# A change to a kernel

A Trainium2 kernel in Tile for eight cores. Each change is traced through the code before it is run; then its result is given, and at the end why.

## The inputs

From the reference program:

~~~python
D_MODEL = 2048
BATCH = 1
SEQ = 256
DEPTH = 1
PLE_DIM = 256
EPS = 1e-6
SSM_WIDTH = D_MODEL // 2
SSM_GROUP = 16
SSM_GROUPS = SSM_WIDTH // SSM_GROUP
SSM_STATE = 64
DT_MIN = 1e-3
DT_MAX = 1e-1
N_HEADS = 8
N_KV_HEADS = 2
HEAD_DIM = 128
ATTN_WIDTH = N_HEADS * HEAD_DIM
Q_LORA_RANK = 512
IDX_HEADS = 16
IDX_DIM = 64
TOPK_MAX = 256
Q_BLOCK = 128
IN_SIZES = (SSM_WIDTH, SSM_WIDTH, Q_LORA_RANK, N_KV_HEADS * HEAD_DIM, N_KV_HEADS * HEAD_DIM,
            ATTN_WIDTH, IDX_DIM, IDX_HEADS, D_MODEL, D_MODEL)
IN_WIDTH = sum(IN_SIZES)
kernel_name = "hybrid_s5_dsa_gated_block"
~~~

## The kernel

This version passes the check below. Parts that the changes do not touch are left out, as marked.

~~~python
from concourse import mybir
import concourse.bass as bass
BF = mybir.dt.bfloat16
F32 = mybir.dt.float32
I32 = mybir.dt.int32
AF = mybir.ActivationFunctionType
OP = mybir.AluOpType
AX = mybir.AxisListType
ET = mybir.EngineType
EPS = 1e-6
MAGIC = 12582912.0
BIG = 1.0e30
MARK = -3.0e38
TWO_PI = 6.283185
G8 = [list(range(8))]
MESH = ("core_a", "core_b", "hbm")
def input_shard_spec():
    return {
        "x": (None, None, MESH),
        "a_re": (None, MESH, None),
        "a_im": (None, MESH, None),
        "log_dt": (None, MESH),
# ... lines 23 to 35 left out
    }
def kernel(tc, ins, outs):
    with tc.manual_schedule(engines={ET.PE, ET.Activation, ET.DVE, ET.Pool, ET.SP}):
        body(tc, ins, outs)
def body(tc, ins, outs):
    nc = tc.nc
    out = outs[0]
    V, S, P, T, Q = nc.vector, nc.scalar, nc.gpsimd, nc.tensor, nc.sync
    pid = nc.partition_id()
    group = {}
    def open_group(outs_, n):
        cm_ = tc.collective(replica_groups=G8, shared_outs=outs_, sems=n)
        cc = cm_.__enter__()
        group.update(cm=cm_, cc=cc, sems=list(cc.sems))
    def close_group():
        group["cm"].__exit__(None, None, None)
    def exchange(dst, src, **kw):
        cc, r = group["cc"], group["sems"].pop(0)
        inc = cc.remote_dma_broadcast_einops(dst, src, remote_sem=r, **kw)
        cc.wait_inc(r, inc, acquire=[dst])
    def allgather(dst, src):
        exchange(dst, src, repeat="R p f -> S p R f")
    def gate(dma, after):
        tc.add_manual_dep(dma.ins, after.ins.name,
                          mybir.DependencyInfo(mybir.DependencyClass.Sync, mybir.DependencyReason.DATA),
                          reason="dma order")
        return dma
    with tc.sbuf_pool(name="sb", bufs=1) as sb, tc.psum_pool(name="ps", bufs=6) as psp, \
            tc.psum_pool(name="pl", bufs=1) as psl:
        def ps(shape, dt=F32, name="ps"):
            return psp.tile(shape, dt, name=name, tag="ps")
        def sbt(shape, dt, name, tag=None):
            return sb.tile(shape, dt, name=name, tag=tag or name)
        winv = ins["w_in"][0].rearrange("(k p) n -> p k n", p=128)
        xs = sbt([128, 2, 256], BF, "xs")
        Q.dma_start(out=xs[:], in_=ins["x"][0].rearrange("(a p) f -> p a f", p=128))
# ... lines 72 to 74 left out
        S.dma_start(out=ldt[:], in_=ins["log_dt"][0].rearrange("(t g) -> t g", g=2))
        S.dma_start(out=prg[:], in_=ins["g_mix"][0].rearrange("(k p) -> k p", p=128))
        S.dma_start(out=pra[0:4, :], in_=ins["a_re"][0].rearrange("(t g) n -> t (g n)", g=2))
        S.dma_start(out=pra[4:8, :], in_=ins["a_im"][0].rearrange("(t g) n -> t (g n)", g=2))
        prq = sbt([4, 128], BF, "prq")
        S.dma_start(out=prq[:], in_=ins["g_q"][0].rearrange("(k p) -> k p", p=128))
        wq = sbt([128, 2, 8, 128], BF, "wq")
        wqv = ins["w_in"][0].rearrange("(r two p) n -> p two r n", two=2, p=128)
        for kk in range(2):
            for h in range(2):
                Q.dma_start(out=wq[:, kk, 4 * h:4 * h + 4, :], in_=wqv[:, kk, 4 * h:4 * h + 4, bass.ds(pid * 128 + 2048, 128)])
        brn = sbt([128, 2, 4, 16], BF, "brn")
        Q.dma_start(out=brn[:, 0], in_=ins["b_re"][0].rearrange("(t g) n c -> (g n) t c", g=2))
        Q.dma_start(out=brn[:, 1], in_=ins["b_im"][0].rearrange("(t g) n c -> (g n) t c", g=2))
        wk = sbt([128, 16, 80], BF, "wk")
        Q.dma_start(out=wk[:], in_=winv[:, :, 4096:4176])
        crn = sbt([128, 2, 64], BF, "crn")
        Q.dma_start(out=crn[:, 0], in_=ins["c_re"][0].rearrange("g c n -> (g c) n"))
        Q.dma_start(out=crn[:, 1], in_=ins["c_im"][0].rearrange("g c n -> (g c) n"))
        wuqi = sbt([128, 4, 128], BF, "wuqi")
        Q.dma_start(out=wuqi[:], in_=ins["w_uq_idx"][0].rearrange("(k p) n -> p k n", p=128)[:, :, bass.ds(pid * 128, 128)])
        wuq = sbt([128, 4, 128], BF, "wuq")
        Q.dma_start(out=wuq[:], in_=ins["w_uq"][0].rearrange("(k p) n -> p k n", p=128)[:, :, bass.ds(pid * 128, 128)])
        prb = sbt([8, 128], BF, "prb")
        V.memset(prb[:], 0.0)
        Q.dma_start(out=prb[4:5, 0:64], in_=ins["g_kidx"][0:1, :])
        Q.dma_start(out=prb[5:6, :], in_=ins["d_skip"][0:1, :])
        Q.dma_start(out=prb[6:8, :], in_=ins["g_ple"][0].rearrange("(k p) -> k p", p=128))
        xts = [sbt([128, 8, 256], BF, "xt0", "B"), sbt([128, 8, 256], BF, "xt1")]
        ssg = sbt([128, 8, 2], F32, "ssg")
        e1 = sbt([128, 8, 256], BF, "e1")
        e1l = sbt([128, 8, 256], BF, "e1l")
        kf = sbt([128, 8, 32], F32, "kf")
# ... lines 108 to 114 left out
        expo = sbt([128, 2], F32, "expo")
        V.memset(expo[:], -0.5)
        warm = sbt([128, 2], F32, "warm")
        S.activation(warm[:], expo[:], AF.Exp)
        onesf = sbt([128, 128], F32, "onesf")
        V.memset(onesf[:], 1.0)
        onesb = sbt([128, 512], BF, "onesb")
        idf = sbt([128, 128], F32, "idf")
        P.affine_select(out=idf[:], in_=onesf[:], pattern=[[-1, 128]], compare_op=OP.is_equal,
                        fill=0.0, base=0, channel_multiplier=1)
        V.memset(onesb[:], 1.0)
        idb = sbt([128, 128], BF, "idb")
        V.tensor_copy(idb[:], idf[:])
        jv = sbt([128, 5, 4], F32, "jv")
# ... lines 129 to 131 left out
        bd = sbt([128, 2, 4, 4, 2, 16], BF, "bd")
        kd = sbt([128, 3, 128], BF, "kd")
        sel4 = sbt([128, 32], F32, "sel4")
# ... lines 135 to 141 left out
        P.affine_select(out=m01[:], in_=m01[:], pattern=[[1, 480]], compare_op=OP.is_gt,
                        fill=0.0, base=-224, channel_multiplier=-1)
        nc01 = sbt([32, 256], F32, "nc01")
# ... lines 145 to 147 left out
        par = sbt([128, 2], F32, "par")
        onec = sbt([128, 8], F32, "onec")
        V.tensor_reduce(onec[:].unsqueeze(2), idf[:].rearrange("p (a c) -> p a c", c=16), AX.X, OP.add)
        V.tensor_reduce(par[:].unsqueeze(2), onec[:].rearrange("p (t g) -> p g t", g=2), AX.X, OP.add)
        def junk(n):
            j_ps = ps([128, 512])
            for _ in range(n):
                T.matmul(j_ps[:], lhsT=onesb[:, 0:128], rhs=onesb[:], start=True, stop=True)
        def rsqrt_mean(dst, ssq, n, tmp):
            V.tensor_scalar(tmp, ssq, 1.0 / n, EPS, OP.mult, OP.add)
            P.tensor_tensor(dst, tmp, expo[:, 0:tmp.shape[1]], OP.pow)
        ssx = sbt([128, 2], F32, "ssx")
# ... lines 160 to 164 left out
        for kk in range(2):
# ... lines 166 to 172 left out
        gmix = sbt([128, 16], F32, "gmix")
        gm2 = gmix[:].rearrange("p (r two) -> p two r", two=2)
# ... lines 175 to 182 left out
        are, aim = gmc[:, 0:4], gmc[:, 4:8]
        dt_ = sbt([128, 4], F32, "dt_")
# ... lines 185 to 187 left out
        lam, th, kk4, thr, fr, nr, den, ta, tb4, dr, di = (t4[:, i] for i in range(11))
        tu = sbt([128, 276], F32, "tu")
        tr = sbt([128, 276], F32, "tr")
        ag = sbt([128, 276], F32, "ag")
        xh = sbt([128, 16, 256], BF, "xh")
        wqs = sbt([128, 2, 2, 8, 128], BF, "wqs", "wga")
        sn = sbt([128, 2, 276], F32, "sn")
        gall = sbt([128, 8], F32, "gall")
        V.memset(gall[:], 1.0)
        V.tensor_copy(gall[:, 0:4], gmc[:, 12:16])
        grole = sbt([128, 1], F32, "grole")
        V.tensor_copy(grole[:], gall[:, bass.ds(pid, 1)])
        for j in range(4):
            for r_ in range(4 * (j % 2), 4 * (j % 2) + 4):
                gk = gm2[:, j // 2, r_:r_ + 1]
                if r_ % 4 == 3:
                    V.tensor_scalar(wqs[:, 0, j // 2, r_, :], wq[:, j // 2, r_, :], gk, None, OP.mult)
                else:
                    S.activation(wqs[:, 0, j // 2, r_, :], wq[:, j // 2, r_, :], AF.Copy, scale=gk)
            if j == 0:
                S.activation(dt_[:], gmc[:, 8:12], AF.Exp)
                P.tensor_mul(lam, dt_[:], are)
                P.tensor_mul(lamj[:], jv[:], lam.unsqueeze(1).to_broadcast([128, 5, 4]))
                P.tensor_mul(th, dt_[:], aim)
                P.tensor_scalar(kk4, th, 0.15915494309189535, MAGIC, OP.mult, OP.add)
                P.tensor_scalar(kk4, kk4, MAGIC, None, OP.subtract)
                P.tensor_scalar(tb4, kk4, -6.28125, None, OP.mult)
                P.tensor_add(thr, th, tb4)
                P.tensor_scalar(tb4, kk4, -0.0019350051879882812, None, OP.mult)
                P.tensor_add(thr, thr, tb4)
                P.tensor_scalar(tb4, kk4, -3.019916050561733e-07, None, OP.mult)
                P.tensor_add(thr, thr, tb4)
                P.tensor_scalar(fr, thr, 0.15915494309189535, None, OP.mult)
                P.tensor_mul(tu[:, 0:20].rearrange("p (j t) -> p j t", j=5), jv[:], fr.unsqueeze(1).to_broadcast([128, 5, 4]))
                P.tensor_mul(tu[:, 20:276].rearrange("p (t k) -> p t k", t=4), iot[:].unsqueeze(1).to_broadcast([128, 4, 64]),
                             fr.unsqueeze(2).to_broadcast([128, 4, 64]))
                P.tensor_scalar(tr[:], tu[:], MAGIC, MAGIC, OP.add, OP.subtract)
                P.tensor_sub(ag[:], tr[:], tu[:])
                P.tensor_mul(den, are, are)
                P.tensor_mul(ta, aim, aim)
                P.tensor_add(den, den, ta)
# ... lines 229 to 236 left out
        q_ps = psl.tile([128, 256], F32, name="q_ps", tag="l")
        for kk in range(2):
            for r_ in range(8):
                for z in range(2):
                    T.matmul(q_ps[:], lhsT=wqs[:, z, kk, r_, :], rhs=xts[kk][:, r_, :],
                             start=(kk == 0 and r_ == 0 and z == 0), stop=(kk == 1 and r_ == 7 and z == 1))
        V.reciprocal(den, den)
        P.tensor_mul(dr, are, den)
        P.tensor_mul(di, aim, den)
        magt = sbt([128, 4, 64], F32, "magt")
        P.tensor_copy(magt[:], mg5[:, 4, :].unsqueeze(2).to_broadcast([128, 4, 64]))
        P.memset(magt[:, :, 0:1], 0.0)
        cd = sbt([128, 2, 2, 64], BF, "cd")
        cT = sbt([128, 3, 4, 32], F32, "cT")
        cT_ps = ps([128, 2, 128], BF)
        for g in range(2):
            P.tensor_scalar(cd[:, :, g, :], crn[:], par[:, g:g + 1], None, OP.mult)
        xof = sbt([128, 2, 8, 32], F32, "xof")
        xo = sbt([128, 2, 2, 8, 32], BF, "xo")
        for kk in range(2):
            V.tensor_mul(xof[:, kk], xts[kk][:, :, bass.ds(pid * 32, 32)], gm2[:, kk].unsqueeze(2).to_broadcast([128, 8, 32]))
        S.copy(xo[:, 0], xof[:])
        V.tensor_sub(xo[:, 1], xof[:], xo[:, 0])
        kfs = sbt([128, 32], F32, "kfs")
        V.memset(kfs[:], 0.0)
        e1s = sbt([128, 2, 256], BF, "e1s")
        V.tensor_scalar(e1s[:, 0, :], q_ps[:], grole[:], None, OP.mult)
        allgather(e1[:], e1s[:, 0, :])
        V.scalar_tensor_tensor(e1s[:, 1, :], q_ps[:], grole[:], e1s[:, 0, :], OP.mult, OP.subtract)
        allgather(e1l[:], e1s[:, 1, :])
        k_ps = ps([80, 32])
        for z in range(2):
            for k in range(16):
                T.matmul(k_ps[:], lhsT=wk[:, k, :], rhs=xo[:, z, k % 2, k // 2, :], start=(k == 0 and z == 0), stop=(k == 15 and z == 1))
        S.activation(sn[:, 1, :], ag[:], AF.Sin, scale=0.5 * TWO_PI)
        S.activation(sn[:, 0, :], ag[:], AF.Sin, scale=-TWO_PI)
        for k in range(8):
            V.tensor_scalar(xh[:, k, :], xts[k % 2][:, k // 2, :], gmix[:, k:k + 1], None, OP.mult)
        g_e1 = V.tensor_copy(kfs[0:80, :], k_ps[:])
        allgather(kf[:], kfs[:])
        pb_ps = ps([128, 8], BF)
        T.transpose(pb_ps[:], prb[:], idb[0:8, 0:8])
        pc = sbt([128, 8], F32, "pc")
        V.tensor_copy(pc[:], pb_ps[:])
        wu = sbt([128, 16, 128], BF, "wu")
        gate(Q.dma_start(out=wu[:], in_=winv[:, :, bass.ds(pid * 128, 128)]), g_e1)
        for i in range(2):
            T.transpose(cT_ps[:, i, :], cd[:, i].rearrange("p g n -> p (g n)"), idb[:])
        S.copy(cT[:, 0].rearrange("p t c -> p (t c)"), cT_ps[:, 0, :])
        S.activation(cT[:, 1:3].rearrange("p i t c -> p (i t c)"), cT_ps[:].rearrange("p i c -> p (i c)"), AF.Copy, scale=-1.0)
        junk(7)
        cn = sbt([128, 276], F32, "cn")
        pw = sbt([128, 2, 5, 4], F32, "pw")
        V.scalar_tensor_tensor(cn[:], sn[:, 1, :], -2.0, sn[:, 1, :], OP.mult, OP.mult)
        V.tensor_mul(pw[:, 1], mg5[:], sn[:, 0, 0:20].rearrange("p (j t) -> p j t", j=5))
        for k in range(8, 11):
            V.tensor_scalar(xh[:, k, :], xts[k % 2][:, k // 2, :], gmix[:, k:k + 1], None, OP.mult)
        V.scalar_tensor_tensor(pw[:, 0], cn[:, 0:20].rearrange("p (j t) -> p j t", j=5), 1.0, mg5[:], OP.add, OP.mult)
        tab = sbt([128, 2, 4, 64], BF, "tab")
        fre = sbt([128, 2, 4], F32, "fre")
        ai_ = pw[:, 1, 1, :]
        V.tensor_scalar(nr, pw[:, 0, 1, :], 1.0, None, OP.subtract)
        V.tensor_mul(ta, ai_, dr)
        V.tensor_mul(tb4, nr, di)
        V.tensor_sub(fre[:, 1], ta, tb4)
        V.tensor_mul(ta, nr, dr)
        V.tensor_mul(tb4, ai_, di)
        V.tensor_add(fre[:, 0], ta, tb4)
        for k in range(11, 16):
            V.tensor_scalar(xh[:, k, :], xts[k % 2][:, k // 2, :], gmix[:, k:k + 1], None, OP.mult)
        f0 = fre[:, 0].unsqueeze(2).to_broadcast([128, 4, 16])
        f1 = fre[:, 1].unsqueeze(2).to_broadcast([128, 4, 16])
        bb = sbt([128, 2, 4, 16], F32, "bb")
# ... lines 310 to 314 left out
        V.tensor_sub(bb[:, 0], bb[:, 0], bt[:, 0])
        V.tensor_add(bb[:, 1], bb[:, 1], bt[:, 1])
        rtmp = sbt([128, 2], F32, "rtmp")
        rst = sbt([128, 2], F32, "rst")
        bm = sbt([128, 4, 4, 4, 16], F32, "bm")
        def pwb(i, w):
            return pw[:, i, 0:4, :].unsqueeze(3).to_broadcast([128, 4, 4, w])
        def bbb(i):
            return bb[:, i].unsqueeze(1).to_broadcast([128, 4, 4, 16])
        cm = sbt([128, 4, 4, 4, 32], F32, "cm", "D")
        cv = sbt([128, 2, 4, 4, 32], BF, "cv")
        def ctb(i):
            return cT[:, i].unsqueeze(1).to_broadcast([128, 4, 4, 32])
        P.tensor_mul(cm[:, 0], pwb(0, 32), ctb(0))
        P.tensor_mul(cm[:, 1], pwb(1, 32), ctb(2))
        V.tensor_reduce(ssx[:].unsqueeze(2), ssg[:].rearrange("p r a -> p a r"), AX.X, OP.add)
        rsqrt_mean(rst[:], ssx[:], 2048.0, rtmp[:])
        V.tensor_mul(bm[:, 2], pwb(0, 16), bbb(1))
        V.tensor_mul(bm[:, 3], pwb(1, 16), bbb(0))
        for g in range(2):
            lo, hi = 64 * g, 64 * g + 64
            P.tensor_add(bd[lo:hi, 1, :, :, g, :], bm[lo:hi, 2], bm[lo:hi, 3])
        P.tensor_add(cv[:, 0], cm[:, 0], cm[:, 1])
        P.tensor_mul(cm[:, 2], pwb(1, 32), ctb(1))
        S.copy(tab[:, 1], sn[:, 0, 20:276].rearrange("p (t k) -> p t k", t=4))
        e1qs = sbt([128, 5, 256], BF, "e1qs")
        qqs = []
        for w in (wuqi, wuq):
            qq = ps([128, 256])
            for k in range(4):
                T.matmul(qq[:], lhsT=w[:, k, :], rhs=e1[:, k, :], start=(k == 0), stop=False)
            qqs.append(qq)
        for w, qq in zip((wuqi, wuq), qqs):
            for k in range(4):
                T.matmul(qq[:], lhsT=w[:, k, :], rhs=e1l[:, k, :], start=False, stop=(k == 3))
        dg = sbt([128, 2, 128], F32, "dg")
        for a in range(2):
            V.tensor_scalar(dg[:, a, :], idf[:], rst[:, a:a + 1], None, OP.mult)
        rb_ps = ps([128, 256])
        for a in range(2):
            T.matmul(rb_ps[:, a * 128:(a + 1) * 128], lhsT=onesf[:], rhs=dg[:, a, :], start=True, stop=True)
        u_ps = ps([128, 256])
        for k in range(16):
            T.matmul(u_ps[:], lhsT=wu[:, k, :], rhs=xh[:, k, :], start=(k == 0), stop=(k == 15))
        kf2 = kf[:].rearrange("p r t -> p (r t)")
        kx = sbt([128, 2, 256], BF, "kx")
        S.activation(kx[0:64, 0, :], kf2[0:64, :], AF.Copy, scale=pc[0:64, 4:5])
        V.tensor_mul(bm[:, 0], pwb(0, 16), bbb(0))
        V.tensor_mul(bm[:, 1], pwb(1, 16), bbb(1))
        V.scalar_tensor_tensor(kx[0:64, 1, :], kf2[0:64, :], pc[0:64, 4:5], kx[0:64, 0, :], OP.mult, OP.subtract)
        for g in range(2):
            lo, hi = 64 * g, 64 * g + 64
            V.tensor_sub(bd[lo:hi, 0, :, :, g, :], bm[lo:hi, 0], bm[lo:hi, 1])
        S.activation(e1qs[:, 4, :], q_ps[:], AF.Square)
        for n in range(2):
            S.copy(e1qs[:, 2 * n, :], qqs[n][:])
            g_q = V.tensor_sub(e1qs[:, 2 * n + 1, :], qqs[n][:], e1qs[:, 2 * n, :])
        exchange(e1q[:], e1qs[:], rearrange="R p x (S r) -> S p x R r")
        P.tensor_mul(cm[:, 3], pwb(0, 32), ctb(2))
        P.tensor_add(cv[:, 1], cm[:, 2], cm[:, 3])
        ksq = sbt([64, 256], F32, "ksq")
        S.activation(ksq[:], kf2[0:64, :], AF.Square)
        rbc = sbt([128, 256], F32, "rbc")
        S.copy(rbc[:], rb_ps[:])
# ... lines 379 to 384 left out
        gate(Q.dma_start(out=wza[:], in_=winv[:, :, bass.ds(pid * 128 + 3072, 128)]), g_q)
        Q.dma_start(out=wzs[:], in_=winv[:, :, bass.ds(pid * 128 + 1024, 128)])
        pr = sbt([128, 2, 256], BF, "pr")
        Q.dma_start(out=pr[:], in_=ins["p"][0, 0].rearrange("(a p) f -> p a f", p=128))
        wple = sbt([128, 2, 256], BF, "wple")
        Q.dma_start(out=wple[:], in_=ins["w_ple"][0].rearrange("(k p) n -> p k n", p=128))
        grow = sbt([1, 2, 256], BF, "grow")
        Q.dma_start(out=grow[:, 0, :], in_=ins["g_ple_post"][0:1, :])
        Q.dma_start(out=grow[:, 1, :], in_=ins["g_final"].rearrange("(o f) -> o f", o=1))
# ... lines 394 to 398 left out
        Q.dma_start(out=wgs[:], in_=winv[:, :, bass.ds(pid * 256 + 4176, 256)])
# ... lines 400 to 403 left out
        Q.dma_start(out=wso[:], in_=ins["w_ssm_out"][0].rearrange("(k p) n -> p k n", p=128))
        Q.dma_start(out=wga[:], in_=winv[:, :, bass.ds(pid * 256 + 6224, 256)])
        bT = sbt([128, 2, 4, 128], BF, "bT")
        for i in range(2):
            bT_ps = ps([128, 4, 128], BF)
            for j in range(4):
                T.transpose(bT_ps[:, j, :], bd[:, i, j].rearrange("p t g c -> p (t g c)"), idb[:])
            S.copy(bT[:, i], bT_ps[:])
        S.copy(kx[64:128, 0, :], kx[0:64, 0, :])
        V.tensor_copy(kx[64:128, 1, :], kx[0:64, 1, :])
        kst = sbt([128, 4, 2], F32, "kst")
        ks_ps = ps([128, 2])
        for a in range(2):
            T.matmul(ks_ps[:, a:a + 1], lhsT=ksq[:, a * 128:(a + 1) * 128], rhs=onesf[0:64, 0:1], start=True, stop=True)
        V.tensor_mul(kst[:, 0], rst[:], rst[:])
        wi = sbt([16, 32], F32, "wi")
        V.tensor_copy(wi[:], kfs[64:80, :])
        wsel_ps = ps([128, 4])
        for j in range(4):
            rhs = idf[0:16, 0:16].rearrange("p (b j a) -> p j a b", b=2, j=4)[:, j]
            T.matmul(wsel_ps[32 * j:32 * j + 32, :].rearrange("p (a b) -> p a b", a=2), lhsT=wi[:], rhs=rhs, start=True, stop=True)
        V.scalar_tensor_tensor(kst[:, 1], ks_ps[:], 1.0 / 64.0, kst[:, 0], OP.mult, OP.mult)
        V.tensor_scalar(kst[:, 1], kst[:, 1], EPS, None, OP.add)
        P.tensor_tensor(kst[:, 2], kst[:, 1], expo[:], OP.pow)
        ub = sbt([128, 256], BF, "ub")
        V.tensor_mul(ub[:], u_ps[:], rbc[:])
        V.tensor_scalar(tab[:, 0], cn[:, 20:276].rearrange("p (t k) -> p t k", t=4), 1.0, None, OP.add)
        wsel = sbt([128, 4], F32, "wsel")
        V.tensor_copy(wsel[:], wsel_ps[:])
        wred = sbt([128, 4, 32], F32, "wred")
        for m in range(4):
            V.tensor_scalar(wred[:, m, :], sel4[:], wsel[:, m:m + 1], None, OP.mult)
        bu = sbt([128, 2, 4, 64], BF, "bu")
        u4 = ub[:].rearrange("p (k i) -> p i k", i=4)
        for t in range(4):
            b_ps = ps([128, 2, 64])
            for i in range(2):
                for j in range(4):
                    T.matmul(b_ps[:, i, :], lhsT=bT[32 * t:32 * t + 32, i, 3 - j, :], rhs=u4[32 * t:32 * t + 32, j, :],
                             start=(j == 0), stop=(j == 3), tile_position=(32 * t, 0))
            S.copy(bu[:, :, t, :], b_ps[:])
        dd = sbt([128, 128], BF, "dd")
        V.tensor_scalar(dd[:], idb[:], pc[:, 5:6], None, OP.mult)
        kt_ps = ps([128, 3, 32])
        for tau in range(3):
            for t in range(4):
                for i in range(2):
                    T.matmul(kt_ps[32 * t:32 * t + 32, tau, :], lhsT=bd[:, i, tau, t].rearrange("p g c -> p (g c)"),
                             rhs=cv[:, i, 0, t, :], start=(i == 0), stop=(i == 1), tile_position=(0, 32 * t))
        for t in range(4):
            S.copy(kd[32 * t:32 * t + 32, :, 32 * t:32 * t + 32], kt_ps[32 * t:32 * t + 32])
        S.activation(warm[:], expo[:], AF.Tanh)
        V.tensor_add(kd[:, 0, :], kd[:, 0, :], dd[:])
        V.tensor_mul(kst[:, 3], kst[:, 2], rst[:])
        dk = sbt([128, 2, 128], F32, "dk")
        for a in range(2):
            V.tensor_scalar(dk[:, a, :], idf[:], kst[:, 3, a:a + 1], None, OP.mult)
# ... lines 461 to 469 left out
        rk_ps = ps([32, 256])
        for a in range(2):
            T.matmul(rk_ps[:, a * 128:(a + 1) * 128], lhsT=onesf[:, 0:32], rhs=dk[:, a, :], start=True, stop=True)
        rkb = sbt([32, 256], F32, "rkb")
        S.copy(rkb[:], rk_ps[:])
        sc_ps = ps([32, 256])
        for m in range(4):
            T.matmul(sc_ps[:], lhsT=wred[:, m, :], rhs=rel[:, m, :], start=(m == 0), stop=(m == 3))
        rt = sbt([128, 4, 4, 64], BF, "rt")
        vr = sbt([128, 2, 4, 64], BF, "vr")
# ... lines 480 to 500 left out
        cs_ps = psl.tile([128, 2], F32, name="cs_ps", tag="l")
# ... lines 502 to 506 left out
        for i in range(2):
            T.matmul(cs_ps[:, i:i + 1], lhsT=csr[:, i].rearrange("p j r -> p (j r)"), rhs=onesf[:, 0:1], start=True, stop=True)
        wrk = sbt([32, 256], F32, "wrk")
        V.tensor_mul(wrk[:], sc_ps[:], rkb[:])
        V.scalar_tensor_tensor(wrk[:], nc01[:], -BIG, wrk[:], OP.mult, OP.add)
        def proj(w, c0, kr=range(16), pp_=None):
            pp_ = pp_ or ps([128, 256])
            for k in kr:
                T.matmul(pp_[:], lhsT=w[:, k, c0:c0 + 128], rhs=xh[:, k, :], start=(k == 0), stop=(k == 15))
            return pp_
# ... lines 517 to 532 left out
        y_ps = psl.tile([128, 256], F32, name="y_ps", tag="y")
        def y_out():
            yv4 = y_ps[:].rearrange("p (k i) -> p i k", i=4)
            for r in range(4):
# ... lines 537 to 542 left out
                for t in range(4):
                    for i in range(2):
                        o_ = yv4[32 * t:32 * t + 32, r, 1:64] if r < 3 else yv4[32 * t:32 * t + 32, r, :]
                        rh = hh[:, i, t, 0:63] if r < 3 else hh[:, i, t, :]
                        T.matmul(o_, lhsT=cv[:, i, m, t, :], rhs=rh, start=False, stop=(i == 1),
                                 tile_position=(0, 32 * t), skip_group_check=True)
        def v_out():
            for g in range(2):
                v_ps = ps([128, 2, 128], BF)
                for kb in range(2):
                    T.transpose(v_ps[:, kb, :], e1[:, 6 + g, kb * 128:(kb + 1) * 128], idb[:])
                for kb in range(2):
                    S.activation(vt[:, g, kb, :], v_ps[:, kb, :], AF.Copy, scale=rst[:, kb:kb + 1])
        def ple():
            gp_ps = ps([128, 512])
            T.matmul(gp_ps[:], lhsT=onesb[0:1, 0:128], rhs=grow[:].rearrange("o a f -> o (a f)"), start=True, stop=True)
            S.copy(gbc[:].rearrange("p a f -> p (a f)"), gp_ps[:])
            pT_ps = ps([128, 2, 256], BF)
            for k in range(2):
                for a in range(2):
                    T.transpose(pT_ps[:, k, a * 128:(a + 1) * 128], pr[:, a, k * 128:(k + 1) * 128], idb[:])
            S.copy(ppT[:], pT_ps[:])
        def ple_e():
            for a in range(2):
                e_ps = ps([128, 256])
                for k in range(2):
                    T.matmul(e_ps[:], lhsT=ppT[:, k, a * 128:(a + 1) * 128], rhs=wple[:, k, :], start=(k == 0), stop=(k == 1))
                S.activation(jk[:], e_ps[:], AF.Square, accum_out=esq[:, a:a + 1])
                S.copy(ef[:, a, :], e_ps[:])
                P.tensor_mul(ef[:, a, :], ef[:, a, :], gbc[:, 0, :])
        def top0():
            V.tensor_scalar(qrs[:, 0:1], cs_ps[:, 1:2], 1.0 / 128.0, None, OP.mult)
            V.tensor_mul(qrs[:, 1:2], qrs[:, 0:1], qrs[:, 0:1])
# ... lines 576 to 588 left out
            S.activation(y2[:], y2[:], AF.Tanh, scale=2.0 * 0.7978845608028654)
        def top1():
            v_out()
            ple_e()
        def top2():
            zp["zs"] = proj(wzs, 0)
            S.copy(zs[:], zp["zs"][:])
        def top3():
            V.scalar_tensor_tensor(lsc[:], qrs[:, 2:3], 128.0 ** -0.5, qrs[:, 0:1], OP.mult, OP.mult)
            zp["g0"] = proj(wgs, 0)
        def top4():
            V.scalar_tensor_tensor(zab[:], zat[:], 1.0, za[:], OP.add, OP.mult)
            exchange(ez[:], zab[:], rearrange="R p (S r) -> S p R r")
        def top5():
            g_y = V.scalar_tensor_tensor(yb[:], y2[:], 1.0, yh[:], OP.add, OP.mult)
            allgather(e2[:], yb[:])
            gate(Q.dma_start(out=wao[:], in_=ins["w_attn_out"][0].rearrange("(k p) n -> p k n", p=128)), g_y)
            Q.dma_start(out=wo[:], in_=ins["w_o"][0].rearrange("(k p) n -> p k n", p=128))
            P.tensor_mul(zs[:], zs[:], rbc[:])
            S.activation(zst[:], zs[:], AF.Tanh, scale=0.5)
            allgather(eag[:], esq[:])
        def top6():
            pass
        def top7():
            V.scalar_tensor_tensor(zs[:], zst[:], 1.0, zs[:], OP.add, OP.mult)
        fill = [top0, top1, top2, top3, top4, top5, top6, top7]
# ... lines 615 to 716 left out
        gate(Q.dma_start(out=wpg[:], in_=ins["w_ple_gate"][0].rearrange("(k p) n -> p k n", p=128)), g_m[1])
# ... lines 718 to 760 left out
~~~

## The check

Each version is built for the chip and then run in the instruction-level simulator with its race detector on. The run must end, and the outputs must be finite and agree with the reference within bounds. A version can fail by a data race, a semaphore race, a deadlock, NaN or inf, wrong values, a read of memory that it has not written, or a refusal by the build. The simulator fills memory that was never written with NaN and refuses most reads of bytes that still belong to an earlier tile. Tile gives a tile its slot at its first write; tiles of one tag take their slots in the order in which the code first writes them, while other ready work may be reordered; a deadlock over slots is found when the kernel is built.

## Change 1, to the kernel above

~~~diff
--- before.py
+++ after.py
@@ -83,23 +83,23 @@
         for kk in range(2):
             for h in range(2):
                 Q.dma_start(out=wq[:, kk, 4 * h:4 * h + 4, :], in_=wqv[:, kk, 4 * h:4 * h + 4, bass.ds(pid * 128 + 2048, 128)])
+        crn = sbt([128, 2, 64], BF, "crn")
+        Q.dma_start(out=crn[:, 0], in_=ins["c_re"][0].rearrange("g c n -> (g c) n"))
+        Q.dma_start(out=crn[:, 1], in_=ins["c_im"][0].rearrange("g c n -> (g c) n"))
         brn = sbt([128, 2, 4, 16], BF, "brn")
         Q.dma_start(out=brn[:, 0], in_=ins["b_re"][0].rearrange("(t g) n c -> (g n) t c", g=2))
         Q.dma_start(out=brn[:, 1], in_=ins["b_im"][0].rearrange("(t g) n c -> (g n) t c", g=2))
         wk = sbt([128, 16, 80], BF, "wk")
         Q.dma_start(out=wk[:], in_=winv[:, :, 4096:4176])
-        crn = sbt([128, 2, 64], BF, "crn")
-        Q.dma_start(out=crn[:, 0], in_=ins["c_re"][0].rearrange("g c n -> (g c) n"))
-        Q.dma_start(out=crn[:, 1], in_=ins["c_im"][0].rearrange("g c n -> (g c) n"))
-        wuqi = sbt([128, 4, 128], BF, "wuqi")
-        Q.dma_start(out=wuqi[:], in_=ins["w_uq_idx"][0].rearrange("(k p) n -> p k n", p=128)[:, :, bass.ds(pid * 128, 128)])
-        wuq = sbt([128, 4, 128], BF, "wuq")
-        Q.dma_start(out=wuq[:], in_=ins["w_uq"][0].rearrange("(k p) n -> p k n", p=128)[:, :, bass.ds(pid * 128, 128)])
         prb = sbt([8, 128], BF, "prb")
         V.memset(prb[:], 0.0)
         Q.dma_start(out=prb[4:5, 0:64], in_=ins["g_kidx"][0:1, :])
         Q.dma_start(out=prb[5:6, :], in_=ins["d_skip"][0:1, :])
         Q.dma_start(out=prb[6:8, :], in_=ins["g_ple"][0].rearrange("(k p) -> k p", p=128))
+        wuqi = sbt([128, 4, 128], BF, "wuqi")
+        Q.dma_start(out=wuqi[:], in_=ins["w_uq_idx"][0].rearrange("(k p) n -> p k n", p=128)[:, :, bass.ds(pid * 128, 128)])
+        wuq = sbt([128, 4, 128], BF, "wuq")
+        Q.dma_start(out=wuq[:], in_=ins["w_uq"][0].rearrange("(k p) n -> p k n", p=128)[:, :, bass.ds(pid * 128, 128)])
         xts = [sbt([128, 8, 256], BF, "xt0", "B"), sbt([128, 8, 256], BF, "xt1")]
         ssg = sbt([128, 8, 2], F32, "ssg")
         e1 = sbt([128, 8, 256], BF, "e1")
@@ -193,39 +193,39 @@
         wqs = sbt([128, 2, 2, 8, 128], BF, "wqs", "wga")
         sn = sbt([128, 2, 276], F32, "sn")
         gall = sbt([128, 8], F32, "gall")
+        grole = sbt([128, 1], F32, "grole")
+        kfs = sbt([128, 32], F32, "kfs")
         V.memset(gall[:], 1.0)
+        V.memset(kfs[:], 0.0)
         V.tensor_copy(gall[:, 0:4], gmc[:, 12:16])
-        grole = sbt([128, 1], F32, "grole")
         V.tensor_copy(grole[:], gall[:, bass.ds(pid, 1)])
         for j in range(4):
-            for r_ in range(4 * (j % 2), 4 * (j % 2) + 4):
-                gk = gm2[:, j // 2, r_:r_ + 1]
-                if r_ % 4 == 3:
-                    V.tensor_scalar(wqs[:, 0, j // 2, r_, :], wq[:, j // 2, r_, :], gk, None, OP.mult)
-                else:
-                    S.activation(wqs[:, 0, j // 2, r_, :], wq[:, j // 2, r_, :], AF.Copy, scale=gk)
             if j == 0:
                 S.activation(dt_[:], gmc[:, 8:12], AF.Exp)
+                P.tensor_mul(th, dt_[:], aim)
                 P.tensor_mul(lam, dt_[:], are)
+                P.tensor_scalar(kk4, th, 0.15915494309189535, MAGIC, OP.mult, OP.add)
                 P.tensor_mul(lamj[:], jv[:], lam.unsqueeze(1).to_broadcast([128, 5, 4]))
-                P.tensor_mul(th, dt_[:], aim)
-                P.tensor_scalar(kk4, th, 0.15915494309189535, MAGIC, OP.mult, OP.add)
                 P.tensor_scalar(kk4, kk4, MAGIC, None, OP.subtract)
+                P.tensor_mul(den, are, are)
                 P.tensor_scalar(tb4, kk4, -6.28125, None, OP.mult)
+                P.tensor_mul(ta, aim, aim)
                 P.tensor_add(thr, th, tb4)
                 P.tensor_scalar(tb4, kk4, -0.0019350051879882812, None, OP.mult)
+                P.tensor_add(den, den, ta)
                 P.tensor_add(thr, thr, tb4)
                 P.tensor_scalar(tb4, kk4, -3.019916050561733e-07, None, OP.mult)
                 P.tensor_add(thr, thr, tb4)
                 P.tensor_scalar(fr, thr, 0.15915494309189535, None, OP.mult)
-                P.tensor_mul(tu[:, 0:20].rearrange("p (j t) -> p j t", j=5), jv[:], fr.unsqueeze(1).to_broadcast([128, 5, 4]))
                 P.tensor_mul(tu[:, 20:276].rearrange("p (t k) -> p t k", t=4), iot[:].unsqueeze(1).to_broadcast([128, 4, 64]),
                              fr.unsqueeze(2).to_broadcast([128, 4, 64]))
-                P.tensor_scalar(tr[:], tu[:], MAGIC, MAGIC, OP.add, OP.subtract)
-                P.tensor_sub(ag[:], tr[:], tu[:])
-                P.tensor_mul(den, are, are)
-                P.tensor_mul(ta, aim, aim)
-                P.tensor_add(den, den, ta)
+                P.tensor_mul(tu[:, 0:20].rearrange("p (j t) -> p j t", j=5), jv[:], fr.unsqueeze(1).to_broadcast([128, 5, 4]))
+            for r_ in range(4 * (j % 2), 4 * (j % 2) + 4):
+                gk = gm2[:, j // 2, r_:r_ + 1]
+                if r_ % 4 == 3 and j < 3:
+                    V.tensor_scalar(wqs[:, 0, j // 2, r_, :], wq[:, j // 2, r_, :], gk, None, OP.mult)
+                else:
+                    S.activation(wqs[:, 0, j // 2, r_, :], wq[:, j // 2, r_, :], AF.Copy, scale=gk)
             if j == 2:
                 S.activation(mg5[:], lamj[:], AF.Exp)
             for r_ in range(4 * (j % 2), 4 * (j % 2) + 4):
@@ -240,70 +240,97 @@
                 for z in range(2):
                     T.matmul(q_ps[:], lhsT=wqs[:, z, kk, r_, :], rhs=xts[kk][:, r_, :],
                              start=(kk == 0 and r_ == 0 and z == 0), stop=(kk == 1 and r_ == 7 and z == 1))
+        xof = sbt([128, 2, 8, 32], F32, "xof")
+        xo = sbt([128, 2, 2, 8, 32], BF, "xo")
+        rtmp = sbt([128, 2], F32, "rtmp")
+        rst = sbt([128, 2], F32, "rst")
+        def own(kk):
+            V.tensor_mul(xof[:, kk], xts[kk][:, :, bass.ds(pid * 32, 32)], gm2[:, kk].unsqueeze(2).to_broadcast([128, 8, 32]))
+        V.tensor_scalar(tr[:], tu[:], MAGIC, MAGIC, OP.add, OP.subtract)
+        own(0)
+        V.tensor_sub(ag[:], tr[:], tu[:])
+        own(1)
         V.reciprocal(den, den)
+        cd = sbt([128, 2, 2, 64], BF, "cd")
+        for g in range(2):
+            P.tensor_scalar(cd[:, :, g, :], crn[:], par[:, g:g + 1], None, OP.mult)
+        S.activation(sn[:, 1, :], ag[:], AF.Sin, scale=0.5 * TWO_PI)
+        S.activation(sn[:, 0, :], ag[:], AF.Sin, scale=-TWO_PI)
+        V.tensor_reduce(ssx[:].unsqueeze(2), ssg[:].rearrange("p r a -> p a r"), AX.X, OP.add)
+        rsqrt_mean(rst[:], ssx[:], 2048.0, rtmp[:])
         P.tensor_mul(dr, are, den)
         P.tensor_mul(di, aim, den)
+        S.copy(xo[:, 0], xof[:])
+        e1s = sbt([128, 2, 256], BF, "e1s")
+        V.tensor_scalar(e1s[:, 0, :], q_ps[:], grole[:], None, OP.mult)
+        allgather(e1[:], e1s[:, 0, :])
+        g_e1 = V.scalar_tensor_tensor(e1s[:, 1, :], q_ps[:], grole[:], e1s[:, 0, :], OP.mult, OP.subtract)
+        allgather(e1l[:], e1s[:, 1, :])
         magt = sbt([128, 4, 64], F32, "magt")
         P.tensor_copy(magt[:], mg5[:, 4, :].unsqueeze(2).to_broadcast([128, 4, 64]))
         P.memset(magt[:, :, 0:1], 0.0)
-        cd = sbt([128, 2, 2, 64], BF, "cd")
+        V.tensor_sub(xo[:, 1], xof[:], xo[:, 0])
+        dg = sbt([128, 2, 128], F32, "dg")
+        for a in range(2):
+            V.tensor_scalar(dg[:, a, :], idf[:], rst[:, a:a + 1], None, OP.mult)
         cT = sbt([128, 3, 4, 32], F32, "cT")
         cT_ps = ps([128, 2, 128], BF)
-        for g in range(2):
-            P.tensor_scalar(cd[:, :, g, :], crn[:], par[:, g:g + 1], None, OP.mult)
-        xof = sbt([128, 2, 8, 32], F32, "xof")
-        xo = sbt([128, 2, 2, 8, 32], BF, "xo")
-        for kk in range(2):
-            V.tensor_mul(xof[:, kk], xts[kk][:, :, bass.ds(pid * 32, 32)], gm2[:, kk].unsqueeze(2).to_broadcast([128, 8, 32]))
-        S.copy(xo[:, 0], xof[:])
-        V.tensor_sub(xo[:, 1], xof[:], xo[:, 0])
-        kfs = sbt([128, 32], F32, "kfs")
-        V.memset(kfs[:], 0.0)
-        e1s = sbt([128, 2, 256], BF, "e1s")
-        V.tensor_scalar(e1s[:, 0, :], q_ps[:], grole[:], None, OP.mult)
-        allgather(e1[:], e1s[:, 0, :])
-        V.scalar_tensor_tensor(e1s[:, 1, :], q_ps[:], grole[:], e1s[:, 0, :], OP.mult, OP.subtract)
-        allgather(e1l[:], e1s[:, 1, :])
+        for i in range(2):
+            T.transpose(cT_ps[:, i, :], cd[:, i].rearrange("p g n -> p (g n)"), idb[:])
+        S.copy(cT[:, 0].rearrange("p t c -> p (t c)"), cT_ps[:, 0, :])
+        S.activation(cT[:, 1:3].rearrange("p i t c -> p (i t c)"), cT_ps[:].rearrange("p i c -> p (i c)"), AF.Copy, scale=-1.0)
+        pb_ps = ps([128, 8], BF)
+        T.transpose(pb_ps[:], prb[:], idb[0:8, 0:8])
+        pc = sbt([128, 8], F32, "pc")
         k_ps = ps([80, 32])
         for z in range(2):
             for k in range(16):
                 T.matmul(k_ps[:], lhsT=wk[:, k, :], rhs=xo[:, z, k % 2, k // 2, :], start=(k == 0 and z == 0), stop=(k == 15 and z == 1))
-        S.activation(sn[:, 1, :], ag[:], AF.Sin, scale=0.5 * TWO_PI)
-        S.activation(sn[:, 0, :], ag[:], AF.Sin, scale=-TWO_PI)
-        for k in range(8):
-            V.tensor_scalar(xh[:, k, :], xts[k % 2][:, k // 2, :], gmix[:, k:k + 1], None, OP.mult)
-        g_e1 = V.tensor_copy(kfs[0:80, :], k_ps[:])
-        allgather(kf[:], kfs[:])
-        pb_ps = ps([128, 8], BF)
-        T.transpose(pb_ps[:], prb[:], idb[0:8, 0:8])
-        pc = sbt([128, 8], F32, "pc")
-        V.tensor_copy(pc[:], pb_ps[:])
-        wu = sbt([128, 16, 128], BF, "wu")
-        gate(Q.dma_start(out=wu[:], in_=winv[:, :, bass.ds(pid * 128, 128)]), g_e1)
-        for i in range(2):
-            T.transpose(cT_ps[:, i, :], cd[:, i].rearrange("p g n -> p (g n)"), idb[:])
-        S.copy(cT[:, 0].rearrange("p t c -> p (t c)"), cT_ps[:, 0, :])
-        S.activation(cT[:, 1:3].rearrange("p i t c -> p (i t c)"), cT_ps[:].rearrange("p i c -> p (i c)"), AF.Copy, scale=-1.0)
-        junk(7)
+        rb_ps = ps([128, 256])
+        for a in range(2):
+            T.matmul(rb_ps[:, a * 128:(a + 1) * 128], lhsT=onesf[:], rhs=dg[:, a, :], start=True, stop=True)
+        ksq = sbt([64, 32], F32, "ksq")
+        S.activation(ksq[:], k_ps[0:64, :], AF.Square)
+        rbc = sbt([128, 256], F32, "rbc")
+        S.copy(rbc[:], rb_ps[:])
+        ks_ps = ps([64, 32])
+        T.matmul(ks_ps[:], lhsT=onesf[0:64, 0:64], rhs=ksq[:], start=True, stop=True)
+        junk(5)
         cn = sbt([128, 276], F32, "cn")
         pw = sbt([128, 2, 5, 4], F32, "pw")
         V.scalar_tensor_tensor(cn[:], sn[:, 1, :], -2.0, sn[:, 1, :], OP.mult, OP.mult)
         V.tensor_mul(pw[:, 1], mg5[:], sn[:, 0, 0:20].rearrange("p (j t) -> p j t", j=5))
-        for k in range(8, 11):
-            V.tensor_scalar(xh[:, k, :], xts[k % 2][:, k // 2, :], gmix[:, k:k + 1], None, OP.mult)
+        V.tensor_copy(pc[:], pb_ps[:])
         V.scalar_tensor_tensor(pw[:, 0], cn[:, 0:20].rearrange("p (j t) -> p j t", j=5), 1.0, mg5[:], OP.add, OP.mult)
-        tab = sbt([128, 2, 4, 64], BF, "tab")
+        wi = sbt([16, 32], F32, "wi")
+        V.tensor_copy(wi[:], k_ps[64:80, :])
+        V.tensor_scalar(nr, pw[:, 0, 1, :], 1.0, None, OP.subtract)
+        knt = sbt([64, 4, 32], F32, "knt")
+        rbo = rbc[0:64, bass.ds(pid * 32, 32)]
+        half = sbt([64, 32], F32, "half")
+        V.memset(half[:], -0.5)
         fre = sbt([128, 2, 4], F32, "fre")
         ai_ = pw[:, 1, 1, :]
-        V.tensor_scalar(nr, pw[:, 0, 1, :], 1.0, None, OP.subtract)
+        V.tensor_copy(knt[:, 0], rbo)
         V.tensor_mul(ta, ai_, dr)
+        V.tensor_scalar(knt[:, 3], k_ps[0:64, :], pc[0:64, 4:5], None, OP.mult)
         V.tensor_mul(tb4, nr, di)
+        V.tensor_mul(knt[:, 1], knt[:, 0], knt[:, 0])
         V.tensor_sub(fre[:, 1], ta, tb4)
+        V.scalar_tensor_tensor(knt[:, 1], ks_ps[:], 1.0 / 64.0, knt[:, 1], OP.mult, OP.mult)
         V.tensor_mul(ta, nr, dr)
+        V.tensor_scalar(knt[:, 1], knt[:, 1], EPS, None, OP.add)
         V.tensor_mul(tb4, ai_, di)
+        V.tensor_mul(knt[:, 3], knt[:, 3], knt[:, 0])
         V.tensor_add(fre[:, 0], ta, tb4)
-        for k in range(11, 16):
-            V.tensor_scalar(xh[:, k, :], xts[k % 2][:, k // 2, :], gmix[:, k:k + 1], None, OP.mult)
+        cm = sbt([128, 4, 4, 4, 32], F32, "cm", "D")
+        cv = sbt([128, 2, 4, 4, 32], BF, "cv")
+        def pwb(i, w):
+            return pw[:, i, 0:4, :].unsqueeze(3).to_broadcast([128, 4, 4, w])
+        def ctb(i):
+            return cT[:, i].unsqueeze(1).to_broadcast([128, 4, 4, 32])
+        P.tensor_mul(cm[:, 0], pwb(0, 32), ctb(0))
+        P.tensor_tensor(knt[:, 2], knt[:, 1], half[:], OP.pow)
         f0 = fre[:, 0].unsqueeze(2).to_broadcast([128, 4, 16])
         f1 = fre[:, 1].unsqueeze(2).to_broadcast([128, 4, 16])
         bb = sbt([128, 2, 4, 16], F32, "bb")
@@ -312,32 +339,25 @@
         V.tensor_mul(bt[:, 1], brn[:, 0], f1)
         V.tensor_mul(bb[:, 0], brn[:, 0], f0)
         V.tensor_mul(bb[:, 1], brn[:, 1], f0)
+        g_k = V.tensor_mul(kfs[0:64, :], knt[:, 3], knt[:, 2])
+        allgather(kf[:], kfs[:])
+        wu = sbt([128, 16, 128], BF, "wu")
+        gate(Q.dma_start(out=wu[:], in_=winv[:, :, bass.ds(pid * 128, 128)]), g_e1)
         V.tensor_sub(bb[:, 0], bb[:, 0], bt[:, 0])
         V.tensor_add(bb[:, 1], bb[:, 1], bt[:, 1])
-        rtmp = sbt([128, 2], F32, "rtmp")
-        rst = sbt([128, 2], F32, "rst")
         bm = sbt([128, 4, 4, 4, 16], F32, "bm")
-        def pwb(i, w):
-            return pw[:, i, 0:4, :].unsqueeze(3).to_broadcast([128, 4, 4, w])
         def bbb(i):
             return bb[:, i].unsqueeze(1).to_broadcast([128, 4, 4, 16])
-        cm = sbt([128, 4, 4, 4, 32], F32, "cm", "D")
-        cv = sbt([128, 2, 4, 4, 32], BF, "cv")
-        def ctb(i):
-            return cT[:, i].unsqueeze(1).to_broadcast([128, 4, 4, 32])
-        P.tensor_mul(cm[:, 0], pwb(0, 32), ctb(0))
         P.tensor_mul(cm[:, 1], pwb(1, 32), ctb(2))
-        V.tensor_reduce(ssx[:].unsqueeze(2), ssg[:].rearrange("p r a -> p a r"), AX.X, OP.add)
-        rsqrt_mean(rst[:], ssx[:], 2048.0, rtmp[:])
         V.tensor_mul(bm[:, 2], pwb(0, 16), bbb(1))
         V.tensor_mul(bm[:, 3], pwb(1, 16), bbb(0))
-        for g in range(2):
-            lo, hi = 64 * g, 64 * g + 64
-            P.tensor_add(bd[lo:hi, 1, :, :, g, :], bm[lo:hi, 2], bm[lo:hi, 3])
+        V.tensor_mul(bm[:, 0], pwb(0, 16), bbb(0))
+        V.tensor_mul(bm[:, 1], pwb(1, 16), bbb(1))
         P.tensor_add(cv[:, 0], cm[:, 0], cm[:, 1])
-        P.tensor_mul(cm[:, 2], pwb(1, 32), ctb(1))
-        S.copy(tab[:, 1], sn[:, 0, 20:276].rearrange("p (t k) -> p t k", t=4))
+        for k in range(4):
+            S.activation(xh[:, k, :], xts[k % 2][:, k // 2, :], AF.Copy, scale=gmix[:, k:k + 1])
         e1qs = sbt([128, 5, 256], BF, "e1qs")
+        S.activation(e1qs[:, 4, :], q_ps[:], AF.Square)
         qqs = []
         for w in (wuqi, wuq):
             qq = ps([128, 256])
@@ -347,35 +367,57 @@
         for w, qq in zip((wuqi, wuq), qqs):
             for k in range(4):
                 T.matmul(qq[:], lhsT=w[:, k, :], rhs=e1l[:, k, :], start=False, stop=(k == 3))
-        dg = sbt([128, 2, 128], F32, "dg")
-        for a in range(2):
-            V.tensor_scalar(dg[:, a, :], idf[:], rst[:, a:a + 1], None, OP.mult)
-        rb_ps = ps([128, 256])
-        for a in range(2):
-            T.matmul(rb_ps[:, a * 128:(a + 1) * 128], lhsT=onesf[:], rhs=dg[:, a, :], start=True, stop=True)
-        u_ps = ps([128, 256])
-        for k in range(16):
-            T.matmul(u_ps[:], lhsT=wu[:, k, :], rhs=xh[:, k, :], start=(k == 0), stop=(k == 15))
-        kf2 = kf[:].rearrange("p r t -> p (r t)")
-        kx = sbt([128, 2, 256], BF, "kx")
-        S.activation(kx[0:64, 0, :], kf2[0:64, :], AF.Copy, scale=pc[0:64, 4:5])
-        V.tensor_mul(bm[:, 0], pwb(0, 16), bbb(0))
-        V.tensor_mul(bm[:, 1], pwb(1, 16), bbb(1))
-        V.scalar_tensor_tensor(kx[0:64, 1, :], kf2[0:64, :], pc[0:64, 4:5], kx[0:64, 0, :], OP.mult, OP.subtract)
-        for g in range(2):
-            lo, hi = 64 * g, 64 * g + 64
-            V.tensor_sub(bd[lo:hi, 0, :, :, g, :], bm[lo:hi, 0], bm[lo:hi, 1])
-        S.activation(e1qs[:, 4, :], q_ps[:], AF.Square)
         for n in range(2):
             S.copy(e1qs[:, 2 * n, :], qqs[n][:])
             g_q = V.tensor_sub(e1qs[:, 2 * n + 1, :], qqs[n][:], e1qs[:, 2 * n, :])
         exchange(e1q[:], e1qs[:], rearrange="R p x (S r) -> S p x R r")
+        for g in range(2):
+            lo, hi = 64 * g, 64 * g + 64
+            P.tensor_add(bd[lo:hi, 1, :, :, g, :], bm[lo:hi, 2], bm[lo:hi, 3])
+            V.tensor_sub(bd[lo:hi, 0, :, :, g, :], bm[lo:hi, 0], bm[lo:hi, 1])
+        kf2 = kf[:].rearrange("p r t -> p (r t)")
+        kx = sbt([128, 2, 256], BF, "kx")
+        S.copy(kx[0:64, 0, :], kf2[0:64, :])
+        V.tensor_sub(kx[0:64, 1, :], kf2[0:64, :], kx[0:64, 0, :])
+        S.copy(kx[64:128, 0, :], kx[0:64, 0, :])
+        V.tensor_copy(kx[64:128, 1, :], kx[0:64, 1, :])
+        for k in range(4, 16):
+            if k < 10:
+                S.activation(xh[:, k, :], xts[k % 2][:, k // 2, :], AF.Copy, scale=gmix[:, k:k + 1])
+            else:
+                V.tensor_scalar(xh[:, k, :], xts[k % 2][:, k // 2, :], gmix[:, k:k + 1], None, OP.mult)
+        tab = sbt([128, 2, 4, 64], BF, "tab")
+        V.tensor_scalar(tab[:, 0], cn[:, 20:276].rearrange("p (t k) -> p t k", t=4), 1.0, None, OP.add)
+        V.tensor_copy(tab[:, 1], sn[:, 0, 20:276].rearrange("p (t k) -> p t k", t=4))
+        wsel_ps = ps([128, 4])
+        for j in range(4):
+            rhs = idf[0:16, 0:16].rearrange("p (b j a) -> p j a b", b=2, j=4)[:, j]
+            T.matmul(wsel_ps[32 * j:32 * j + 32, :].rearrange("p (a b) -> p a b", a=2), lhsT=wi[:], rhs=rhs, start=True, stop=True)
+        wsel = sbt([128, 4], F32, "wsel")
+        V.tensor_copy(wsel[:], wsel_ps[:])
+        wred = sbt([128, 4, 32], F32, "wred")
+        for m in range(4):
+            V.tensor_scalar(wred[:, m, :], sel4[:], wsel[:, m:m + 1], None, OP.mult)
+        dd = sbt([128, 128], BF, "dd")
+        V.tensor_scalar(dd[:], idb[:], pc[:, 5:6], None, OP.mult)
+        bT = sbt([128, 2, 4, 128], BF, "bT")
+        for i in range(2):
+            bT_ps = ps([128, 4, 128], BF)
+            for j in range(4):
+                T.transpose(bT_ps[:, j, :], bd[:, i, j].rearrange("p t g c -> p (t g c)"), idb[:])
+            S.copy(bT[:, i], bT_ps[:])
+        kt_ps = ps([128, 3, 32])
+        for tau in range(3):
+            for t in range(4):
+                for i in range(2):
+                    T.matmul(kt_ps[32 * t:32 * t + 32, tau, :], lhsT=bd[:, i, tau, t].rearrange("p g c -> p (g c)"),
+                             rhs=cv[:, i, 0, t, :], start=(i == 0), stop=(i == 1), tile_position=(0, 32 * t))
+        u_ps = ps([128, 256])
+        for k in range(16):
+            T.matmul(u_ps[:], lhsT=wu[:, k, :], rhs=xh[:, k, :], start=(k == 0), stop=(k == 15))
+        P.tensor_mul(cm[:, 2], pwb(1, 32), ctb(1))
         P.tensor_mul(cm[:, 3], pwb(0, 32), ctb(2))
         P.tensor_add(cv[:, 1], cm[:, 2], cm[:, 3])
-        ksq = sbt([64, 256], F32, "ksq")
-        S.activation(ksq[:], kf2[0:64, :], AF.Square)
-        rbc = sbt([128, 256], F32, "rbc")
-        S.copy(rbc[:], rb_ps[:])
         kc = sbt([128, 2, 256], F32, "kc")
         kh = sbt([128, 2, 2, 256], BF, "kh")
         P.tensor_add(kc[:], e1[:, 4:6, :], e1l[:, 4:6, :])
@@ -403,36 +445,8 @@
         wo = sbt([128, 16, 256], BF, "wo", "D")
         Q.dma_start(out=wso[:], in_=ins["w_ssm_out"][0].rearrange("(k p) n -> p k n", p=128))
         Q.dma_start(out=wga[:], in_=winv[:, :, bass.ds(pid * 256 + 6224, 256)])
-        bT = sbt([128, 2, 4, 128], BF, "bT")
-        for i in range(2):
-            bT_ps = ps([128, 4, 128], BF)
-            for j in range(4):
-                T.transpose(bT_ps[:, j, :], bd[:, i, j].rearrange("p t g c -> p (t g c)"), idb[:])
-            S.copy(bT[:, i], bT_ps[:])
-        S.copy(kx[64:128, 0, :], kx[0:64, 0, :])
-        V.tensor_copy(kx[64:128, 1, :], kx[0:64, 1, :])
-        kst = sbt([128, 4, 2], F32, "kst")
-        ks_ps = ps([128, 2])
-        for a in range(2):
-            T.matmul(ks_ps[:, a:a + 1], lhsT=ksq[:, a * 128:(a + 1) * 128], rhs=onesf[0:64, 0:1], start=True, stop=True)
-        V.tensor_mul(kst[:, 0], rst[:], rst[:])
-        wi = sbt([16, 32], F32, "wi")
-        V.tensor_copy(wi[:], kfs[64:80, :])
-        wsel_ps = ps([128, 4])
-        for j in range(4):
-            rhs = idf[0:16, 0:16].rearrange("p (b j a) -> p j a b", b=2, j=4)[:, j]
-            T.matmul(wsel_ps[32 * j:32 * j + 32, :].rearrange("p (a b) -> p a b", a=2), lhsT=wi[:], rhs=rhs, start=True, stop=True)
-        V.scalar_tensor_tensor(kst[:, 1], ks_ps[:], 1.0 / 64.0, kst[:, 0], OP.mult, OP.mult)
-        V.tensor_scalar(kst[:, 1], kst[:, 1], EPS, None, OP.add)
-        P.tensor_tensor(kst[:, 2], kst[:, 1], expo[:], OP.pow)
         ub = sbt([128, 256], BF, "ub")
         V.tensor_mul(ub[:], u_ps[:], rbc[:])
-        V.tensor_scalar(tab[:, 0], cn[:, 20:276].rearrange("p (t k) -> p t k", t=4), 1.0, None, OP.add)
-        wsel = sbt([128, 4], F32, "wsel")
-        V.tensor_copy(wsel[:], wsel_ps[:])
-        wred = sbt([128, 4, 32], F32, "wred")
-        for m in range(4):
-            V.tensor_scalar(wred[:, m, :], sel4[:], wsel[:, m:m + 1], None, OP.mult)
         bu = sbt([128, 2, 4, 64], BF, "bu")
         u4 = ub[:].rearrange("p (k i) -> p i k", i=4)
         for t in range(4):
@@ -442,22 +456,8 @@
                     T.matmul(b_ps[:, i, :], lhsT=bT[32 * t:32 * t + 32, i, 3 - j, :], rhs=u4[32 * t:32 * t + 32, j, :],
                              start=(j == 0), stop=(j == 3), tile_position=(32 * t, 0))
             S.copy(bu[:, :, t, :], b_ps[:])
-        dd = sbt([128, 128], BF, "dd")
-        V.tensor_scalar(dd[:], idb[:], pc[:, 5:6], None, OP.mult)
-        kt_ps = ps([128, 3, 32])
-        for tau in range(3):
-            for t in range(4):
-                for i in range(2):
-                    T.matmul(kt_ps[32 * t:32 * t + 32, tau, :], lhsT=bd[:, i, tau, t].rearrange("p g c -> p (g c)"),
-                             rhs=cv[:, i, 0, t, :], start=(i == 0), stop=(i == 1), tile_position=(0, 32 * t))
         for t in range(4):
             S.copy(kd[32 * t:32 * t + 32, :, 32 * t:32 * t + 32], kt_ps[32 * t:32 * t + 32])
-        S.activation(warm[:], expo[:], AF.Tanh)
-        V.tensor_add(kd[:, 0, :], kd[:, 0, :], dd[:])
-        V.tensor_mul(kst[:, 3], kst[:, 2], rst[:])
-        dk = sbt([128, 2, 128], F32, "dk")
-        for a in range(2):
-            V.tensor_scalar(dk[:, a, :], idf[:], kst[:, 3, a:a + 1], None, OP.mult)
         rel = sbt([128, 4, 256], F32, "rel")
         for a in range(2):
             r_ps = ps([128, 2, 256])
@@ -467,14 +467,11 @@
                     T.matmul(r_ps[:, b, :], lhsT=e1q[lo:hi, qa, 4 * b:4 * b + 4, :].rearrange("p h r -> p (h r)"),
                              rhs=kx[lo:hi, ka, :], start=(n == 0), stop=(n == 2), tile_position=(lo, 0))
             S.activation(rel[:, 2 * a:2 * a + 2, :], r_ps[:], AF.Relu)
-        rk_ps = ps([32, 256])
-        for a in range(2):
-            T.matmul(rk_ps[:, a * 128:(a + 1) * 128], lhsT=onesf[:, 0:32], rhs=dk[:, a, :], start=True, stop=True)
-        rkb = sbt([32, 256], F32, "rkb")
-        S.copy(rkb[:], rk_ps[:])
         sc_ps = ps([32, 256])
         for m in range(4):
             T.matmul(sc_ps[:], lhsT=wred[:, m, :], rhs=rel[:, m, :], start=(m == 0), stop=(m == 3))
+        S.activation(warm[:], expo[:], AF.Tanh)
+        V.tensor_add(kd[:, 0, :], kd[:, 0, :], dd[:])
         rt = sbt([128, 4, 4, 64], BF, "rt")
         vr = sbt([128, 2, 4, 64], BF, "vr")
         sc = sbt([128, 2, 4, 64], BF, "sc")
@@ -507,8 +504,7 @@
         for i in range(2):
             T.matmul(cs_ps[:, i:i + 1], lhsT=csr[:, i].rearrange("p j r -> p (j r)"), rhs=onesf[:, 0:1], start=True, stop=True)
         wrk = sbt([32, 256], F32, "wrk")
-        V.tensor_mul(wrk[:], sc_ps[:], rkb[:])
-        V.scalar_tensor_tensor(wrk[:], nc01[:], -BIG, wrk[:], OP.mult, OP.add)
+        V.scalar_tensor_tensor(wrk[:], nc01[:], -BIG, sc_ps[:], OP.mult, OP.add)
         def proj(w, c0, kr=range(16), pp_=None):
             pp_ = pp_ or ps([128, 256])
             for k in kr:
~~~

### Trace

1. The diff, hunk by hunk.
 - Loads: `crn` moves above `brn` and `wk`; `wuqi`/`wuq` move below `prb`. All are on Q, with the same tiles.
 - `gall`/`grole`/`kfs`: the `kfs` memset moves up. In the `j` loop the P chain comes first and is interleaved; `tr` and `ag` leave P; the last V scaling (`j == 3`) goes to S.
 - Front part: `tr`/`ag` on V, `own(kk)`, `rst`, `dg`, the `cT` transposes, `pb_ps`, `k_ps`, `rb_ps`, a new `ks_ps` [64, 32], `junk(5)`, and new tiles `knt` and `half`. `kfs[0:64]` is now normalised before its gather, `wi` is read from `k_ps`, and `wu` is gated on the second `e1s` write.
 - Middle: `cm[:, 0]` earlier; `bm`, `xh`, `e1qs[:, 4]`, `bd`, `kx`, `tab`, `wsel`, `dd`, `bT`, `kt_ps`, `u_ps` reordered; `cm[:, 2]` moved below `u_ps`.
 - Tail: `kst`, `dk`, `rkb` and `rk_ps` removed; `wrk` built from `sc_ps` in one instruction.

2. The P chain in the `j == 0` branch. `kk4` takes th/2π + MAGIC and then loses MAGIC; `tb4` = -6.28125·kk4 is consumed by `thr` before its next write; `den` = are², `ta` = aim², and the sum comes two lines later. `tu` is complete before V reads it for `tr`. `V.reciprocal(den, den)` follows the P add, and `dr`, `di` follow it. Every value has its writer first.

3. Is the new key arithmetic the same function? `rb_ps` column a·128+p holds `rst[p, a]`, copied to `rbc`; `rbo = rbc[0:64, bass.ds(pid * 32, 32)]` picks the own 32 tokens, for core 0 columns 0–31 and for core 7 columns 224–255, the same window `own` takes from `xts`. `ks_ps` = ones[64×64]ᵀ @ `ksq`, so each of 64 rows has the sum over 64 features. `knt[:, 1]` becomes r²·sum/64 + EPS, `knt[:, 2]` its power -0.5, and `knt[:, 3]` = k·g·r. The product goes to `kfs[0:64]`. Formerly the positive factor per key multiplied the score after the Relu; a positive factor passes through Relu, and `wrk` drops `rkb` accordingly. The values agree.

4. Operands of the new instructions. `knt[:, 1]` takes `ks_ps` as its only PSUM tensor, and `knt[:, 3]` takes `k_ps` with a pointer scalar `pc[0:64, 4:5]`, written by the preceding `V.tensor_copy(pc[:], pb_ps[:])`. The Trainium skill's PSUM page allows VectorE one PSUM tensor input, pointer scalars not counted. The P power reads `knt` and `half`, both SBUF. `wrk` reads `nc01` in SBUF and `sc_ps`. `kfs` rows 64–127 stay zero from the memset, and the printed readers of `kf2` take only rows 0–63. All are legal.

5. PSUM slots of tag `ps`, six of them. First writes run cT, pb, k, rb, ks, junk; then qq0, qq1, wsel, bT0, bT1, kt; then u, and later four b, two r, sc. Provided that slots rotate, qq0 needs cT's S reads, qq1 needs the `pc` copy, wsel needs `ksq`, `knt[:, 3]` and `wi`, bT0 needs the `rbc` copy, bT1 the `knt[:, 1]` read, and kt only needs junk's matmuls done. On the same proviso u needs the qq0 readers, which stand before `exchange(e1q...)`. r0 may need `kt_ps` free, and its S copies into `kd` stand before the Relu. No slot waits on a reader placed behind its own writer.

6. Engine queues in the front. T waits on `cd` (P), `xo` (V and S), `dg` (V after the P power), `ksq` (S after `k_ps`). S issues the Sins, `xo[:, 0]`, the `cT` copies, then `ksq`, then `rbc`. No cycle appears: the inputs of each come from earlier lines. Collectives keep the order e1, e1l, kf, e1q, so semaphores are popped alike.

7. Now `cm` and `cv`, whose halves were separated. Who writes `cv[:, 0]`? `P.tensor_add(cv[:, 0], cm[:, 0], cm[:, 1])`, after both products and well above `kt_ps`. Who writes `cv[:, 1]`? The only printed writer is `P.tensor_add(cv[:, 1], cm[:, 2], cm[:, 3])`. In the old text it stood after the `e1q` exchange, above the `kt_ps` block, which was far below the weight loads.

8. Where is it in the new text? The order is: the `bT` loop, the `kt_ps` loops, the sixteen `u_ps` matmuls, then `cm[:, 2]`, `cm[:, 3]`, `cv[:, 1]`. The `kt_ps` matmul reads `rhs=cv[:, i, 0, t, :]` for `i in range(2)`. First trip tau=0, t=0: i=0 reads `cv[:, 0, 0, 0, :]`, written; i=1 reads `cv[:, 1, 0, 0, :]`, 32 bf16 per partition on 128 partitions, not yet written. Middle trip tau=1, t=2, i=1 reads `cv[:, 1, 0, 2, :]`, and the last, tau=2, t=3, i=1, reads `cv[:, 1, 0, 3, :]`; both are the same unwritten half.

9. Could a dependency still put the P add first? The tracker derives RAW from earlier writers; the add comes later in the code, so it becomes a WAR successor that waits for the matmuls. The order is therefore enforced the wrong way round, and no race arises. `cv` has its own tag in a one-buffer pool, and its first write fills only index 0. No memset of `cv` is printed. The bytes of index 1 hold the simulator's never-written fill when T streams them.

10. Remaining places. `bd` halves 0 and 1 are both written before `bT` and `kt_ps`. `tab`, `wsel`, `dd` have their sources above. `kx[64:128]` copies `kx[0:64]` after it is filled. `xh` k=0..15 is complete before `u_ps`. None of these adds a fault.

11. Weighing: the arithmetic, slots and queues close. The `kt_ps` read of `cv[:, 1]` precedes its only writer on every schedule, on all twelve (tau, t) pairs. NaN carried into `kd` and the outputs would only be the consequence; the read of unwritten memory is met first. The forecast is a failure by such a read.

Verdict before the run: it reads memory that it has not written, or goes out of bounds (chance of passing: 3 in 100).

### Result

The version read memory that it had not written, or went out of bounds.

~~~text
concourse.bass_interp.WorkerFailure: Worker process crashed during simulation: 1 (exit code 1), 2 (exit code 1), 3 (exit code 1), 4 (exit code 1), 7 (exit code 1), 8 (exit code 1)
Worker 1 raised RuntimeError: Attempt to read data for sbuf tensor cv_452 (id: 85) accessed memory that's uninitialized
(The other workers' errors are in this exception's `raised`, and on stderr.)
~~~

## Trying a fix

Steps 7 to 9 already found this fault. Worker 1's `cv_452` (id: 85) is the tile `cv`: at i=1 the `kt_ps` matmuls read `cv[:, 1, 0, t, :]`, and its producer follows `u_ps`. The two products and their sum must precede `kt_ps`.

~~~diff
--- before.py
+++ after.py
@@ -407,4 +407,7 @@
                 T.transpose(bT_ps[:, j, :], bd[:, i, j].rearrange("p t g c -> p (t g c)"), idb[:])
             S.copy(bT[:, i], bT_ps[:])
+        P.tensor_mul(cm[:, 2], pwb(1, 32), ctb(1))
+        P.tensor_mul(cm[:, 3], pwb(0, 32), ctb(2))
+        P.tensor_add(cv[:, 1], cm[:, 2], cm[:, 3])
         kt_ps = ps([128, 3, 32])
         for tau in range(3):
@@ -416,7 +419,4 @@
         for k in range(16):
             T.matmul(u_ps[:], lhsT=wu[:, k, :], rhs=xh[:, k, :], start=(k == 0), stop=(k == 15))
-        P.tensor_mul(cm[:, 2], pwb(1, 32), ctb(1))
-        P.tensor_mul(cm[:, 3], pwb(0, 32), ctb(2))
-        P.tensor_add(cv[:, 1], cm[:, 2], cm[:, 3])
         kc = sbt([128, 2, 256], F32, "kc")
         kh = sbt([128, 2, 2, 256], BF, "kh")
~~~

Both halves of `cv` are now written before the twelve i=1 matmuls, which become ordinary readers of the sum. `pw` and `cT` are complete far above, so the three Pool instructions wait on nothing later. No tile or PSUM slot is added. The remaining risk is a second fault hidden by this one, in the rebuilt key normalisation or in a left-out line that still names a removed tile; the trace found neither. Chance of passing: 85 in 100.

The patched version passed the check.

The run confirms the repair: with the two products and the sum above `kt_ps`, the check passes, and no second fault shows. A chip run was not made. The patch cures the fault. It gives up the change's placing of these Pool instructions below `u_ps`: TensorE's queue now holds `u_ps` behind `kt_ps`, which waits for them. Moving the `kt_ps` loops below the place that change 1 gave the add would also supply the order.

## Why change 1 failed

The rule that decides comes from the check: memory that was never written may as a rule not be read as a matmul's `rhs`. The dependency's direction comes from the code's order, so an add placed later can only be held behind the reads. A chip would be harmed: its matmul would take whatever bytes lay there, and the result goes through `kd` (not run). In the first kernel the add stood well above `kt_ps`, which protected it.

The trace in hindsight. The forecast of the failure was right. Steps 7 to 9 decided it: writer found, loops run, and dependency shown to run the wrong way. Step 2 miscounts a little, without effect: the sum into `den` stands three lines after `ta`, not two. Step 5 holds where it says of `kt_ps` that it "only needs junk's matmuls done", provided that slots rotate, though no printed line fixes rotation. Step 3's new key arithmetic and step 6's queue order are borne out by the patched version, which keeps those lines and passes within the bounds. The first message settles what step 9 could only infer from the printed lines, that no left-out line had filled all of the bytes read.

To carry over. When reads are moved up, or a writer down, list the writer of every index that the reads touch, here both halves of `cv`, and check that each still stands above the reads.
